# A change to a kernel

A Trainium2 kernel in raw Bass. Each change is traced through the code before it is run; then its result is given, and at the end why.

## The inputs

From the reference program:

~~~python
D_MODEL = 2048
BATCH = 1
SEQ = 256
DEPTH = 2
MIX_WIDTH = D_MODEL
A_HEAD_DIM = 64
A_WIDTH = 3 * D_MODEL // 8
A_Q_HEADS = A_WIDTH // A_HEAD_DIM
A_KV_HEADS = A_Q_HEADS // 3
A_GROUP = A_Q_HEADS // A_KV_HEADS
A_KV_WIDTH = A_KV_HEADS * A_HEAD_DIM
WINDOW = 128
ATTN_BLOCK = 128
ROPE_THETA = 500000.0
ROT_DIM = A_HEAD_DIM // 4
B_WIDTH = D_MODEL // 4
B_CONV_WIDTH = 31
C_HEAD_DIM = 128
C_HEADS = (MIX_WIDTH - A_WIDTH - B_WIDTH) // C_HEAD_DIM
C_WIDTH = C_HEADS * C_HEAD_DIM
C_CONV_WIDTH = 4
CHUNK = 64
EPS = 1e-6
MAX_POS_OFFSET = 4096
COL_SPLITS = (A_WIDTH, A_KV_WIDTH, A_KV_WIDTH, A_WIDTH,
              2 * B_WIDTH, B_WIDTH,
              3 * C_WIDTH, C_HEADS, C_HEADS, C_WIDTH)
IN_COLS = sum(COL_SPLITS)
EXPAND = 2
D_INNER = EXPAND * D_MODEL
PLE_DIM = 256
N_MIXERS = 2
POOL_WINDOWS = (2, 4, 8, 16)
N_POOL_GROUPS = len(POOL_WINDOWS)
POOL_GROUP_DIM = D_INNER // N_POOL_GROUPS
LRU_HEADS = 16
LRU_BLOCK = D_INNER // LRU_HEADS
CONV_WIDTH = 4
def setup_inputs(seed=0):
    out = dict(first_inputs(seed))
    for name, value in second_inputs(seed + 1).items():
        if name != "x":
            out[name + "_2"] = value
    return out
def setup_inputs(seed=0):
    import zlib
    import numpy as np
    out = dict(_drawn_inputs(seed))
    spreads = {}
    factors = {'norm_w': 2.894,
     'q_norm_w': 8.0,
     'k_norm_w': 8.0,
     'sinks': 18.051,
     'b_conv_b': 5.075,
     'b_ln_w': 8.0,
     'b_ln_b': 8.0,
     'b_pw_b': 6.482,
     'c_onorm_w': 5.056,
     'conv_b_2': 26.952,
     'lru_ba_2': 194.001,
     'lru_bx_2': 64.0,
     'g_ple_in_2': 32.84,
     'g_pre_2': 6.934,
     'g_post_2': 8.0,
     'pool_b_2': 8.0,
     'pool_scale_2': 8.0,
     'lru_wa_2': 4.732,
     'g_ple_out_2': 8.0}
    for name, (base, spread) in spreads.items():
        noise = np.random.default_rng([zlib.crc32(name.encode()), seed]).standard_normal(out[name].shape)
        drawn = base * np.exp(spread * noise) if base else spread * noise
        out[name] = __import__('jax').numpy.asarray(drawn.astype(out[name].dtype))
    for name, factor in factors.items():
        out[name] = (out[name] * factor).astype(out[name].dtype)
    return out
~~~

## The kernel

This version passes the check below. Parts that the changes do not touch are left out, as marked.

~~~python
import numpy as np
import concourse.bass as bass
from concourse import mybir
from contextlib import ExitStack
F32 = mybir.dt.float32
F32R = mybir.dt.float32r
I32 = mybir.dt.int32
ALU = mybir.AluOpType
ACT = mybir.ActivationFunctionType
AX = mybir.AxisListType
T = 256
NRAW = 5
# ... lines 13 to 16 left out
PIECES = (1, 1, 1, 1, 2, 2, 2, 2, 2, 2)
NP = len(PIECES)
LNEXP = "natural_log_exp_and_others"
SEMS = ("warm", "head", "near", "tab", "pos", "xt0", "xt1", "xt2", "xt3", "xt4", "xt5", "xt6", "xt7", "xt8", "xt9", "w0", "w1", "w2", "w3", "w4", "saved", "back", "gpost0", "gpost1", "gpost2", "gpost3", "gple", "pT", "out",
        "chunk", "half", "norm_p", "dn_p", "cf_p", "at_p",
        "hi", "ev_a", "norm_a", "dn_a", "cf_a", "at_a", "y_a", "u_a", "step_a", "post_a",
        "lo", "ev_v", "norm_v", "dn_v", "cf_v", "at_v", "y_v", "x_v", "uc_v", "d_v", "z_v", "step_v", "post_v")
def piece(i):
    return range(sum(PIECES[:i]), sum(PIECES[:i + 1]))
def plan():
# ... lines 27 to 30 left out
    for i in range(NP):
        ch.append(("w_in", 0, piece(i)[0], PIECES[i], 2048, 512))
# ... lines 33 to 100 left out
def const_columns():
# ... lines 102 to 115 left out
    c["ones"] = np.ones((128, 128))
# ... lines 117 to 132 left out
def table_order():
    first = ["eps", "norm_w", "ones", "ident", "invf", "b_conv_w", "b_conv_b", "c_conv_w", "c_a_log", "c_dt_bias"]
# ... lines 135 to 155 left out
    def to(self, name, *key):
        return self.sem[name], self.at[name, key] if self.final else 1
# ... lines 158 to 168 left out
    def wait_ge(self, sem, value):
        if self.seen.get(id(sem), 0) < value:
            self.seen[id(sem)] = value
            self.e.wait_ge(sem, value)
def rest(n):
    for _ in range(n):
# ... lines 175 to 190 left out
def program(nc, wall, tab, pos_d, pT_d, xin, xT_d, gpost_d, gplo_d, xsave, out):
# ... lines 192 to 197 left out
    with ctx:
# ... lines 199 to 216 left out
        SQ0 = over("SQ0", 4096, [128, 16, 256])
# ... lines 218 to 226 left out
        up, to = K.up, K.to
# ... lines 228 to 257 left out
        ident, ones = tbl("ident"), tbl("ones")
        NH, NM = AT["ones"] + 128, AT["c_dt_bias"] + 12
# ... lines 260 to 299 left out
        def hl_of(n, kt):
            return ("norm_v", n, "hl", kt | 1 if n in (1, 2) and kt < 12 else kt)
# ... lines 302 to 325 left out
        def load_x(e, i):
            ks = piece(i)
            e.dma_start(X0[:, ks.start:ks.stop, :], xT_d[:, 256 * ks.start:256 * ks.stop].rearrange(
                "p (k t) -> p k t", t=256)).then_inc(*up(f"xt{i}", by=16))
        def sync(e, w):
            K_slot = [0]
            off = 0
            for c, (name, l, k0, nk, c0, n) in enumerate(chunks):
                if c == NP + 4:
                    e.dma_start(TB[:, NM:], tab[:, NM:]).then_inc(*up("tab", by=16))
                if c == NP:
# ... lines 337 to 346 left out
                if 1 < c < NP:
# ... lines 348 to 354 left out
        def tensor(e, w):
# ... lines 356 to 358 left out
            def mm(o, l, r, start=True, stop=True):
                return e.matmul(o, l, r, start=start, stop=stop, skip_group_check=True)
# ... lines 361 to 380 left out
            class Group:
# ... lines 382 to 386 left out
                def feed(self, kts=None, col=0, half=None, hi_first=False):
                    c = here["c"]
                    name, l, k0, nk, c0, n = chunks[c]
                    if c in split_no:
# ... lines 391 to 393 left out
                        if not hi_first:
# ... lines 395 to 401 left out
                    for kl, kt in enumerate(kts):
                        for r in () if hi_first else self.ready(kt):
                            w.wait_ge(*to(*r))
                        x = self.src(kt)
# ... lines 406 to 412 left out
                        if hi_first:
                            passes = ((hi, x[0]), (lo, x[0]), (hi, x[1]))
                            w.wait_ge(*to("norm_a", 0, "hh", kt))
                        for n_p, (wt, s) in enumerate(passes):
                            if hi_first and n_p:
                                for r in ((("lo", c),), self.ready(kt))[n_p - 1]:
# ... lines 419 to 422 left out
                            if self.mode == "wide":
                                for j in range(4):
                                    i = mm(self.bank[j][:, 512 - s.shape[1]:512], wt[:, kl, 128 * j:128 * j + 128], s,
                                           start=first, stop=last)
                            elif self.mode == "cm":
                                for j in range(self.ncols // 128):
                                    i = mm(self.bank[j // 2][:, 256 * (j % 2):256 * (j % 2) + 256],
                                           wt[:, kl, col + 128 * j:col + 128 * j + 128], s,
                                           start=first and j % 2 == 0, stop=last)
                            else:
                                for j in range(2):
                                    i = mm(self.bank[j][:, 0:self.ncols], s[:, 128 * j:128 * j + 128],
                                           wt[:, kl, col:col + self.ncols], start=first, stop=last)
                            if end and half is None:
                                i.then_inc(*up("chunk", c))
                            elif end:
                                i.then_inc(*up("half", *half))
                        self.done += 1
                        for _ in range(4 * (kl + 1) // nk - 4 * kl // nk):
                            pump()
                    if half is None:
                        here["c"] += 1
                def halves(self, l):
                    c = here["c"]
                    name, _, k0, nk, c0, n = chunks[c]
                    hi, lo = (v[:, i, 0:nk * n].rearrange("p (k n) -> p k n", k=nk)
                              for v, i in ((WH, split_no[c] % NSPL), (WL, c % NRAW)))
                    w.wait_ge(*to("lo", c))
                    for j in range(2):
                        for kl in range(nk):
                            x = self.src(k0 + kl)
                            for n_p, (wt, s) in enumerate(((lo, x[:, 0]), (hi, x[:, 1]), (hi, x[:, 0]))):
                                i = mm(self.bank[j][:, 0:n], s[:, 128 * j:128 * j + 128], wt[:, kl], start=False,
                                       stop=(kl == nk - 1 and n_p == 2))
                        i.then_inc(*(up("chunk", c) if j else up("half", "t0", l)))
                    self.done += nk
                    here["c"] += 1
                    for _ in range(4):
                        pump()
                def all(self):
                    while self.done < self.nk:
                        self.feed()
            def from_h(kt):
                return H[:, kt]
            def from_y(kt):
                return YC[:, kt - 10] if 10 <= kt < 14 else H[:, kt]
            def proj(n, ncols, mode="cm"):
                Group(from_h, lambda kt: [hl_of(n, kt)], ncols, mode, 16).all()
            def turn(n, i, *ready):
                both = [side(("norm", n, k), ("norm_a", n, "xt", k + 1) if n in (1, 2) and i < 3 else
                             ("norm_v", n, "hl", k + 1)) for k in (4 * i, 4 * i + 2)]
                if n < 3 or i:
                    w.wait_ge(*to(*ready))
                for t in range(2):
                    if n >= 3 and i == 0:
                        w.wait_ge(*(to(*ready) if t else to("x_v", "first", ready[1], ready[2])))
                    for k, b in zip((4 * i, 4 * i + 2), both):
                        for j in range(2):
                            c = 128 * (k + j)
                            o = e.transpose(b[:, 256 * j + 128 * t:256 * j + 128 * t + 128], X[:, t, c:c + 128], ident)
                        if t:
# ... lines 484 to 496 stand in the diff
                b = side(("norm", 0, "sm"), ("norm_v", 0, "sm"))
                for t in range(2):
                    o = e.transpose(b[:, 128 * t:128 * t + 128], RBT[:, 128 * t:128 * t + 128], ident)
                o.then_inc(*up("norm_p", 0, "sm"))
            def opening(n, *steps, mode="cm"):
                def factors():
                    yield from rest(13 if n == 4 else 11)
                    b = side(("norm", n, "rb"), ("norm_v", n, "rb"))
                    w.wait_ge(*to("norm_v", n, "diag"))
                    mm(b[:, 0:256], ones, SM[:, 704:960]).then_inc(*up("norm_p", n, "rb"))
                    yield
                g = Group(from_h, lambda kt: [hl_of(n, kt)], 512, mode, 16)
                if mode != "tm":
                    begin(factors())
                for k in range(4):
                    g.feed()
                    if k < len(steps):
                        turn(n, *steps[k])
            def decays(l):
                yield from rest(12)
                w.wait_ge(*to("dn_v", l, "g"))
                b = side(("dn", l, "gc"), ("dn_v", l, "gc"))
                mm(b[:, 0:12], tbl("cum"), gs[:, 12:24])
                mm(b[:, 16:28], ones, gs[:, 12:24], start=False).then_inc(*up("dn_p", l, "gc"))
                for k in range(3):
                    b = side(("dn", l, "eg", k), ("dn_v", l, "di", k), ("dn_a", l, "eg", k))
                    for j in range(4):
                        u = 4 * k + j
                        i = mm(b[:, 128 * j:128 * j + 128], gs[:, 12 + u:13 + u].to_broadcast([128, 128]),
                               tbl("cum"), start=(j == 0))
                    i.then_inc(*up("dn_p", l, "eg", k))
            def delta_net(l):
                yield from rest(21 + 8)
                sq = sc(0, 3072)
                w.wait_ge(*to("dn_a", l, "sq"))
                for k in range(6):
                    b = side(("dn", l, "ss", k), ("dn_a", l, "ln", k))
                    mm(b, ones, sq[:, 512 * k:512 * k + 512]).then_inc(*up("dn_p", l, "ss", k))
                yield from rest(11)
                for k in range(3):
                    b = side(("dn", l, "bt", k), ("dn_v", l, "kb", k))
                    for j in range(4):
                        u = 4 * k + j
                        i = mm(b[:, 128 * j:128 * j + 128], gs[:, u:u + 1].to_broadcast([128, 128]), ident,
                               start=(j == 0))
                    i.then_inc(*up("dn_p", l, "bt", k))
                yield from rest(8)
                for k in range(3):
                    for which, rhs_ in (("kk", KB), ("kq", CQ)):
                        b = side(("dn", l, which, k), ("dn_v", l, which, k))
                        w.wait_ge(*to("dn_v", l, "kb", 2))
                        for j in range(4):
                            us = slice(128 * (4 * k + j), 128 * (4 * k + j) + 128)
                            i = mm(b[:, 128 * j:128 * j + 128], CK[:, us], rhs_[:, us], start=(j == 0))
                        i.then_inc(*up("dn_p", l, which, k))
# ... lines 552 to 563 left out
                for k in range(2):
                    b = side(("dn", l, "tu", k), ("dn_a", l, "tu", k))
                    w.wait_ge(*to("dn_v", l, "uu", 1 + k))
                    for rows, at, near, wide, first in blocks(k):
                        i = mm(b[rows, at], UU[rows, wide], ident[rows, rows], start=first)
# ... lines 569 to 580 left out
                def upper_of_lower(m):
                    for k in range(2):
                        b = side(("dn", l, "tr", m, k), ("dn_a", l, "u", m, k))
                        if m == 64:
                            for rows, at, near, wide, first in blocks(k):
                                i = mm(b[rows, at], TC[rows, near], ident[rows, rows], start=first)
# ... lines 587 to 592 left out
                for m in LEVELS[:-1]:
# ... lines 594 to 599 left out
                    if m == 4:
                        for k in range(2):
                            for rows, at, near, wide, first in blocks(k):
                                i = mm(bs[k][rows, at], DS[rows, wide], TC[rows, near], start=first)
                            i.then_inc(*up("dn_p", l, "x", m, k))
                    else:
                        for q in range(6):
                            for k, rows in enumerate((lo, hi)):
                                for u in (2 * q, 2 * q + 1):
                                    wide = slice(128 * u + 64 * k, 128 * u + 64 * k + 64)
                                    i = mm(bs[k][(lo, hi)[u % 2], 64 * q:64 * q + 64], DS[rows, wide],
# ... lines 611 to 620 left out
                    for u in range(12):
                        for r, rows in enumerate((lo, hi)):
                            if m == 4:
                                i = mm(bs[u // 6][rows, 64 * (u % 6):64 * (u % 6) + 64],
# ... lines 625 to 628 left out
                            else:
                                held, there = by_head(r, u)
                                i = mm(bs[u % 2][rows, 64 * (u // 2):64 * (u // 2) + 64], UC[held, there],
# ... lines 632 to 636 left out
                for k in range(2):
                    b = side(("dn", l, "x", 128, k), ("dn_v", l, "x", 128, k))
                    for u in range(6 * k, 6 * k + 6):
                        i = mm(b[hi, 64 * (u % 6):64 * (u % 6) + 64], DS[lo, 128 * u + 64:128 * u + 128],
# ... lines 641 to 644 left out
                for k in range(2):
# ... lines 646 to 648 left out
                    for u in range(6 * k, 6 * k + 6):
                        i = mm(b[lo, 64 * (u % 6):64 * (u % 6) + 64], XC[hi, 64 * u:64 * u + 64],
# ... lines 651 to 654 left out
                for k in range(3):
                    b = side(("dn", l, "uv", k), ("dn_a", l, "uv", k))
                    for j in range(4):
                        us = slice(128 * (4 * k + j), 128 * (4 * k + j) + 128)
                        i = mm(b[:, 128 * j:128 * j + 128], UU[:, us], RV[:, us], start=(j == 0))
                    i.then_inc(*up("dn_p", l, "uv", k))
                for k in range(2):
                    b = side(("dn", l, "wk", k), ("dn_a", l, "wk", k))
                    for h in range(3 * k, 3 * k + 3):
                        us = slice(256 * h + 128, 256 * h + 256)
                        i = mm(b[:, 128 * (h % 3):128 * (h % 3) + 128], RW[:, us], UU[:, us], start=(h % 3 == 0))
# ... lines 666 to 670 left out
                for k in range(2):
                    b = side(("dn", l, "kv", k), ("dn_a", l, "s", k))
                    for h in range(3 * k, 3 * k + 3):
                        i = mm(b[:, 128 * (h % 3):128 * (h % 3) + 128], KD[:, of(0, h)], U2[:, of(0, h)],
                               start=(h % 3 == 0))
                    i.then_inc(*up("dn_p", l, "kv", k))
                for k in range(2):
                    b = side(("dn", l, "o", 0, k), ("dn_a", l, "o", 0, k))
                    for h in range(3 * k, 3 * k + 3):
                        i = mm(b[:, 128 * (h % 3):128 * (h % 3) + 128], U2[:, of(0, h)], DI[:, of(0, h)],
# ... lines 681 to 684 left out
                for k in range(2):
                    b = side(("dn", l, "ws", k), ("dn_v", l, "vn", k))
                    for h in range(3 * k, 3 * k + 3):
                        i = mm(b[:, 128 * (h % 3):128 * (h % 3) + 128], WT[:, of(1, h)], SS[:, 128 * h:128 * h + 128],
# ... lines 689 to 692 left out
                for k in range(2):
                    b = side(("dn", l, "o", 1, k), ("dn_a", l, "o", 1, k))
                    for h in range(3 * k, 3 * k + 3):
                        o = b[:, 128 * (h % 3):128 * (h % 3) + 128]
                        hs = slice(128 * h, 128 * h + 128)
                        mm(o, SS[:, hs], CQ[:, of(1, h)], start=(h % 3 == 0), stop=False)
                        i = mm(o, VN[:, hs], DI[:, of(1, h)], start=False)
# ... lines 700 to 702 left out
                for k in range(3):
                    b = side(("dn", l, "on", k), ("dn_a", l, "on", k))
                    mm(b, ones, DI[:, 512 * k:512 * k + 512]).then_inc(*up("dn_p", l, "on", k))
            def conformer(l):
# ... lines 707 to 709 left out
                for m in range(4):
                    i = mm(b[:, 0:256], ones, ACC[:, m, :], start=(m == 0), stop=(m == 3))
# ... lines 712 to 714 left out
                w.wait_ge(*to("cf_a", l, "sq"))
                for m in range(4):
                    i = mm(b[:, 0:256], ones, CFT[:, 256 * m:256 * m + 256], start=(m == 0), stop=(m == 3))
                i.then_inc(*up("cf_p", l, "var"))
                yield
            def attention(l):
# ... lines 721 to 727 left out
                    b = side(("at", l, "qt", k), ("at_a", l, "qt", k))
                    for j in range(2):
                        n = 2 * k + j
                        for t in range(2):
                            src = q4[:, t, 2 * n:2 * n + 2, :].rearrange("p a d -> p (a d)") if n < 6 else \
                                kr[:, t, n - 6, :, :].rearrange("p r d -> p (r d)")
                            i = e.transpose(b[:, 256 * j + 128 * t:256 * j + 128 * t + 128], src, ident)
                    i.then_inc(*up("at_p", l, "qt", k))
                yield from rest(3)
                def scores(q):
                    w.wait_ge(*to("at_a", l, "qt", 4))
                    for h in range(4 * q, 4 * q + 4):
                        b = side(("at", l, "s", h), ("at_v", l, "s", h))
                        b0 = 64 * (h % 2)
                        mm(b[:, 0:128], qt[b0:b0 + 64, h // 2, 0:128], kt2[b0:b0 + 64, h // 3, 0:128])
                        mm(b[:, 128:384], qt[b0:b0 + 64, h // 2, 128:256], kt2[b0:b0 + 64, h // 3, 0:256],
                           start=False).then_inc(*up("at_p", l, "s", h))
                def turned(q):
                    w.wait_ge(*to("at_v", l, "p", q))
                    for n in range(3 * q, 3 * q + 3):
                        b = side(("at", l, "turn", n), ("at_a" if n % 2 else "at_v", l, "turn", n))
                        for j in range(4):
                            u = 4 * n + j
                            i = e.transpose(b[:, 128 * j:128 * j + 128], AP_[:, 128 * u:128 * u + 128], ident)
                        i.then_inc(*up("at_p", l, "turn", n))
                scores(0)
                yield from rest(8)
                scores(1)
                yield from rest(3)
                turned(0)
                yield from rest(5)
                scores(2)
                yield from rest(2)
                turned(1)
                yield from rest(7)
                turned(2)
                yield from rest(3)
                av = AV.rearrange("p (t d) -> p t d", t=2)
                s3 = AS.rearrange("p (h c) -> p h c", h=12)
                w.wait_ge(*to("at_a", l, "turn", 7))
                w.wait_ge(*to("at_v", l, "turn", 8))
                for n in range(3):
                    b = side(("at", l, "av", n), ("at_v", l, "av", n))
                    for j in range(2):
                        for q in range(2):
                            h = 4 * n + 2 * j + q
                            o = b[64 * q:64 * q + 64, 256 * j:256 * j + 256]
                            vs = slice(64 * (h // 3), 64 * (h // 3) + 64)
                            mm(o[:, 0:128], av[:, 0, vs], s3[:, h, 0:128], start=(j == 0))
                            mm(o[:, 128:256], av[:, 0, vs], s3[:, h, 128:256], start=False, stop=False)
                            i = mm(o[:, 128:256], av[:, 1, vs], s3[:, h, 256:384], start=False)
                    i.then_inc(*up("at_p", l, "av", n))
                yield
            def block1(l):
                if l:
# ... lines 783 to 790 stand in the diff
                dc = begin(decays(l), first=True)
                for _ in range(3):
                    proj(l, 512)
                finish(dc)
                dn = begin(delta_net(l), first=True)
                proj(l, 512)
                proj(l, 256)
                proj(l, 512)
                proj(l, 256)
                proj(l, 512)
                proj(l, 512, "tm")
                proj(l, 512, "tm")
                finish(dn)
                att = begin(attention(l))
                proj(l, 512)
                finish(cf)
                Group(lambda kt: ACC[:, kt, :], lambda kt: [("cf_a", l, "silu")], 512, "cm", 4).all()
                proj(l, 256)
                def mk():
                    return Group(from_y, lambda kt: [("y_v", l, kt - kt % 2)], 512, "tm", 16)
                ga, gb = mk(), mk()
                for g in (ga, gb):
                    for _ in range(3):
                        g.feed()
                finish(att)
                ga.all()
                gb.all()
                n, g16 = l + 1, 20 * l + 16
                gc = mk()
                gc.feed()
                turn(n, 0, "ev_v", g16)
                gc.feed()
                turn(n, 1, "ev_v", g16 + 1)
                gc.all()
                gd = mk()
                for k in SOON:
                    gd.feed()
                    if k == 0:
                        turn(n, 2, "ev_v", g16 + 2)
            def out_part(l, g, halves=1):
                if l == 0:
                    def ready(kt):
                        return [("y_v", "pool", g, (kt - 8 * g) // 4)]
                else:
                    def ready(kt):
                        n = 2 * g + (kt - 8 * g) // 4
                        return [("y_v", "lru", n, (kt % 4) // 2 if n == 7 else 0)]
                for hf in range(halves):
                    for i in range(4):
                        Group(lambda kt: YS[:, kt - 8 * g], ready, 512, "tm",
                              8 // halves).all()
            def pool_layer():
                assert here["g"] + 1 == POOL_G[0]
                def load_u(g):
                    if g:
                        proj(2, 512, "wide")
                    else:
                        opening(2, (3, "ev_v", 39))
                    proj(2, 512, "wide")
                load_u(0)
                for g in range(4):
                    proj(2, 512, "wide")
                    proj(2, 512, "wide")
                    if g > 0:
                        out_part(0, g - 1)
                    for i in range(2):
                        Group(lambda kt: D[:, kt], lambda kt: [("d_v", g, kt // 4)], 512, "wide",
                              8).all()
# ... lines 859 to 861 left out
            def lru_layer():
                def gates(n):
# ... lines 864 to 870 left out
                    for k0 in (0, 4):
                        wt = W[:, c % NRAW, :].rearrange("p (k n) -> p k n", k=8)[:, k0:k0 + 4, :]
                        for kl in range(2):
                            for h in range(2):
                                for j in range(2):
                                    i = mm(bank(g, k0 // 2 + h)[:, 256 * j:256 * j + 256],
# ... lines 877 to 883 left out
                    for _ in range(4):
# ... lines 885 to 889 left out
                for n in range(8):
                    if n < 7:
                        proj(4, 512, "wide")
                        proj(4, 512, "wide")
# ... lines 894 to 898 left out
                proj(4, 512, "wide")
                out_part(1, 3, halves=2)
            def post(l, n):
                for i in range(4):
                    g = Group(lambda kt: (PTH[:, kt], PTL[:, kt]), lambda kt: [("d_v", "pT", l)], 512, "tm", 2)
                    g.feed(kts=range(2), col=512 * (i % 2), half=None if i == 1 or i == 3 else (l, i))
# ... lines 905 to 907 left out
                for i in range(2):
                    proj(n, 512, "tm")
                g = Group(from_h, lambda kt: [hl_of(n, kt)], 512, "tm", 16)
                for _ in range(3):
                    g.feed()
                g.halves(l)
            w.wait_ge(*to("warm"))
            for i in range(WARM):
                mm(PS[:, 3968:4096], RBT[:, 0:128], RBT[:, 128:256])
# ... lines 917 to 922 left out
        def scalar(e, w):
# ... lines 924 to 942 left out
            def tick(again=False):
                if not again:
                    high(here["c"] + NSPL - 1)
                    here["c"] += 1
                for _ in range(4):
                    pump()
            def group(n):
                for _ in range(n):
                    tick()
# ... lines 952 to 954 left out
            def sumsq(sid, i, scratch, v, ready):
                if i == 0 and sid > 1:
                    w.wait_ge(*to("norm_v", "sum", sid - 1))
# ... lines 958 to 960 left out
                for t in range(2):
                    act(scratch, v[:, t, 512 * i:512 * i + 512], ACT.Square, "norm_a", "ss", sid, i, t,
                        accum_out=SM[:, 4 * t + i:4 * t + i + 1])
            def rstd(sid, o):
                w.wait_ge(*to("norm_v", "sum", sid))
                act(o, SM[:, 8:10], ACT.Ln, scale=1.0 / 2048, bias=tb("eps"))
                act(o, o, ACT.Exp, "norm_a", "rstd", sid, scale=-0.5, bias=0.0)
# ... lines 968 to 972 left out
            def skip(n):
                for _ in range(n):
                    tick()
# ... lines 976 to 979 left out
            def turned(n, k, dst, *name):
                w.wait_ge(*to("norm_p", n, k))
                for j in range(2):
                    act(dst[:, k + j, :], sbank("norm", n, k)[:, 256 * j:256 * j + 256], ACT.Copy,
                        "norm_a", n, *name, k + j, scale=TB[:, gain[n] + k + j:gain[n] + k + j + 1], lag=j)
# ... lines 985 to 989 left out
            def entry(n):
                def upper_of(k, after):
                    w.wait_ge(*to("chunk", free_h[n, after]))
                    act(HH[:, k:k + 2, :], XT[:, k:k + 2, :], ACT.Copy, "norm_a", n, "hh", k + 1)
# ... lines 994 to 1052 left out
            def delta_net(l):
                yield from rest(21)
                act(sc(0, 3072), sc(4662, 3072), ACT.Square, "dn_a", l, "sq")
# ... lines 1056 to 1116 left out
            def conformer(l, g):
# ... lines 1118 to 1128 left out
                act(CFT, ACC.rearrange("p m c -> p (m c)"), ACT.Square, "cf_a", l, "sq")
# ... lines 1130 to 1140 left out
            def attention(l):
# ... lines 1142 to 1144 left out
                act(SQ, QK, ACT.Square, "at_a", l, "sq")
# ... lines 1146 to 1191 left out
            def block1(l):
                if l:
                    tick()
# ... lines 1195 to 1197 left out
                    tick()
                    e.dma_start(xs_d, X[:, :, :]).then_inc(*up("saved", l, by=16))
                else:
                    for i in range(NP):
                        if i < NSPL - 1:
                            high(i)
                        else:
                            tick()
# ... lines 1206 to 1208 left out
                        ks = piece(i)
                        for k in ks:
                            act(HH[:, k, :], X0[:, k, :], ACT.Copy, "norm_a", 0, "hh", k,
                                scale=TB[:, gain[0] + k:gain[0] + k + 1])
                        act(SQ0[:, ks.start:ks.stop, :], X0[:, ks.start:ks.stop, :], ACT.Square, "norm_a", 0, "sq", i)
                    tick()
                    tick()
                    w.wait_ge(*to("norm_p", 0, "rb"))
                    act(RBT[:, :], sbank("norm", 0, "rb")[:, 0:256], ACT.Ln, scale=1.0 / 2048, bias=tb("eps"))
                    act(RBT[:, :], RBT[:, :], ACT.Exp, "norm_a", 0, "rb", scale=-0.5, bias=0.0)
                if l:
                    tick()
                skip(1)
                cf = begin(conformer(l, skip(4)))
                if not l:
                    w.wait_ge(*to("norm_v", "rope"))
                    act(ROPE, ROPE, ACT.Sin, "norm_a", "rope")
                if not l:
                    w.wait_ge(*to("norm_v", 0, "sm"))
# ... lines 1228 to 1263 left out
                for _ in range(6):
                    tick()
# ... lines 1266 to 1268 left out
                for _ in range(4):
                    tick()
# ... lines 1271 to 1301 left out
            def pool_layer():
                def windows(g, i):
                    for _ in range(3):
# ... lines 1305 to 1311 left out
                def load_u(g):
                    for i in range(2):
                        if (g, i) == (0, 0):
                            tick()
# ... lines 1316 to 1318 left out
                            tick()
                            load_pt(0)
                            tick()
# ... lines 1322 to 1355 left out
            def lru_layer():
# ... lines 1357 to 1369 left out
                def chain(n):
# ... lines 1371 to 1377 left out
                    for k, c_ in enumerate(cut):
# ... lines 1379 to 1383 left out
                        act(SQ2[:, c_], R[:, c_], ACT.Square, "step_a", "sq", n, k)
# ... lines 1385 to 1398 left out
                tick()
# ... lines 1400 to 1402 left out
                tick()
# ... lines 1404 to 1439 left out
                for n in range(8):
# ... lines 1441 to 1450 left out
                    tick()
# ... lines 1452 to 1463 left out
            def post(l, n):
                rstd(3 + 4 * l, SM[:, 12:14])
                for i in range(4):
                    tick(again=i in (0, 2))
# ... lines 1468 to 1485 left out
                for k in range(2):
                    tick()
# ... lines 1488 to 1494 left out
                def square(i, t):
                    w.wait_ge(*to("post_v", "m", l, i, t))
                    act(JUNK, E[:, t, 512 * i:512 * i + 512], ACT.Square, "norm_a", "ss", 5 + 4 * l, i, t,
                        accum_out=SM[:, 4 * t + i:4 * t + i + 1])
                for i in range(3):
# ... lines 1500 to 1502 left out
                    if i == 0:
                        w.wait_ge(*to("norm_v", "sum", 4 + 4 * l))
# ... lines 1505 to 1522 left out
        def vector(e, w):
# ... lines 1524 to 1534 left out
            def tt(o, a, b, op, *sig, lag=0):
                before(lag)
                e.tensor_tensor(o, a, b, op).then_inc(*after(sig))
# ... lines 1538 to 1546 left out
            def copy(o, a, *sig, lag=0):
                before(lag)
                e.tensor_copy(o, a).then_inc(*after(sig))
            def reduce(o, a, op, *sig, lag=0):
                before(lag)
                e.tensor_reduce(o, a, AX.X, op).then_inc(*after(sig))
            def recip(o, a, *sig):
                before()
                e.reciprocal(o, a).then_inc(*after(sig))
            def zero(o, *sig):
                before()
                e.memset(o, 0.0).then_inc(*after(sig))
            def low(c):
                if c >= NCH or c not in split_no:
                    return
                s, m = split_no[c], chunks[c][3] * chunks[c][5]
                w.wait_ge(*to("hi", c))
                e.tensor_tensor(WL[:, c % NRAW, 0:m], W[:, c % NRAW, 0:m], WH[:, s % NSPL, 0:m].bitcast(F32),
                                ALU.subtract).then_inc(*up("lo", c))
            def tick(again=False):
                if not again:
                    low(here["c"] + NSPL - 1)
                    here["c"] += 1
                for _ in range(4):
                    pump()
            def group(n):
                for _ in range(n):
                    tick()
                here["g"] += 1
                w.wait_ge(*to("chunk", here["c"] - 1))
                return here["g"] - 1
            def group_ahead(n):
                for _ in range(n - 1):
                    tick()
                w.wait_ge(*to("chunk", here["c"]))
                here["c"] += 1
                for _ in range(4):
                    pump()
                here["g"] += 1
                return here["g"] - 1
            def total(sid):
                w.wait_ge(*to("norm_a", "ss", sid, *((2, 1) if sid in (5, 9) else (3, 1))))
                if sid > 1:
                    w.wait_ge(*to("norm_a", "rstd", sid - 1))
                reduce(SM[:, 8:10], SM[:, 0:8].rearrange("p (t g) -> p t g", t=2), ALU.add, "norm_v", "sum", sid)
            gain = {0: AT["norm_w"], 1: AT["norm_w"] + 16, 2: AT["g_pre_2"], 3: AT["g_ple_in_2"],
                    4: AT["g_pre_2"] + 16, 5: AT["g_ple_in_2"] + 16}
            def lower(n, i):
                for k in range(4 * i, 4 * i + 4):
                    w.wait_ge(*to("norm_a", n, "hh", k | 1))
                    stt(HL[:, k, :], sbank("norm", n, k - k % 2)[:, 256 * (k % 2):256 * (k % 2) + 256],
                        TB[:, gain[n] + k:gain[n] + k + 1], HH[:, k, :].bitcast(F32), ALU.mult, ALU.subtract,
                        "norm_v", n, "hl", k, lag=k % 4)
            def lower_x(i):
                for j, k in enumerate(piece(i)):
# ... lines 1602 to 1607 stand in the diff
                    tt(HL[:, k:k + 2, :], XT[:, k:k + 2, :], HH[:, k:k + 2, :].bitcast(F32), ALU.subtract,
                       "norm_v", n, "hl", k + 1)
                yield from rest(5)
                for k in (0, 2):
                    lower_of(k)
                    yield
                yield from rest(2)
                lower_of(4)
                yield from rest(4)
                for k in (6, 8):
                    lower_of(k)
                    yield
                yield
                lower_of(10)
                yield
            def first_opening():
# ... lines 1624 to 1630 stand in the diff
                w.wait_ge(*to("chunk", here["c"] - 1))
                return here["g"] - 1
            def opening(n, sid):
                tick()
                if n == 4:
                    lower(n, 2)
                    tick()
                if n:
                    lower(n, 3)
                total(sid)
                w.wait_ge(*to("norm_a", "rstd", sid))
                for t in range(2):
                    ts(DIAG[:, t, :], ident, SM[:, 10 + t:11 + t], None, ALU.mult, None,
                       *(("norm_v", n, "diag") if t else ()), lag=t)
                for _ in range(1 if n == 4 else 2):
                    tick()
                w.wait_ge(*to("norm_p", n, "rb"))
                copy(RBT[:, :], sbank("norm", n, "rb")[:, 0:256], "norm_v", n, "rb")
                tick()
                here["g"] += 1
                w.wait_ge(*to("chunk", here["c"] - 1))
                return here["g"] - 1
            def scaled(dst, g, nb=2):
                for b in range(nb):
                    tt(dst(b), pair(bank(g, b)), rb(2), ALU.mult, *(("ev_v", g) if b == nb - 1 else ()), lag=b)
            def summed(dst, g):
                w.wait_ge(*to("ev_a", g))
                for b in range(2):
                    tt(dst(b), dst(b), sums(g, b, 1), ALU.add, lag=b)
                for b in range(2):
                    tt(dst(b), dst(b), rb(2), ALU.mult, *(("ev_v", g) if b else ()), lag=1)
            def rope_tables():
                posf, ang, kk = SM[:, 12:14], SM[:, 16:32], SM[:, 32:48]
                w.wait_ge(*to("near"))
                w.wait_ge(*to("pos"))
                copy(posf, POSI[:, 0:2])
                for t in range(2):
                    ts(ang[:, 8 * t:8 * t + 8], tbl("invf", 8), posf[:, t:t + 1], None, ALU.mult, None)
                C1, C2 = 6.28125, float(np.float32(2 * np.pi - 6.28125))
                C3 = float(np.float32(2 * np.pi - 6.28125 - float(np.float32(2 * np.pi - 6.28125))))
                MAGIC = 12582912.0
                lim = 3.1415925
                for shift, add, dst in ((0.0, 0.0, ROPE[:, 0:16]), (0.25, float(np.float32(np.pi / 2)), ROPE[:, 16:32])):
                    ts(kk, ang, float(1 / (2 * np.pi)), shift, ALU.mult, ALU.add)
                    ts(kk, kk, MAGIC, None, ALU.add, None)
                    ts(kk, kk, -MAGIC, None, ALU.add, None)
                    stt(dst, kk, -C1, ang, ALU.mult, ALU.add)
                    stt(dst, kk, -C2, dst, ALU.mult, ALU.add)
                    stt(dst, kk, -C3, dst, ALU.mult, ALU.add)
                    ts(dst, dst, add, lim, ALU.add, ALU.min)
                    ts(dst, dst, -lim, None, ALU.max, None, *(("norm_v", "rope") if shift else ()))
            def softplus(o, x, s, n, *ready):
                e_, z, q = s[:, 0:n], s[:, n:2 * n], s[:, 2 * n:3 * n]
                w.wait_ge(*to(*ready))
                ts(z, e_, 2.0, None, ALU.add, None)
# ... lines 1686 to 1690 left out
                for k in (15, 13, 11, 9, 7, 5, 3):
                    stt(e_, e_, 1.0 / k, q, ALU.add, ALU.mult)
                yield
                stt(e_, e_, 1.0, z, ALU.add, ALU.mult)
                ts(e_, e_, 2.0, None, ALU.mult, None)
                stt(o, x, 0.0, e_, ALU.max, ALU.add)
            def taps(l, i, n):
# ... lines 1698 to 1700 left out
                for k in range(3):
                    for m in range(n):
                        wk = TB[:, wo + 18 * k + 4 * i + m:wo + 18 * k + 4 * i + m + 1]
                        end = ("dn_v", l, "tap", i) if k == 2 and m == n - 1 else ()
                        stt(CT[:, 4 * i + m, :], RAW[:, 4 * i + m, k:k + 256], wk, CT[:, 4 * i + m, :], ALU.mult,
                            ALU.add, *end, lag=n - 1 if k else m)
                        yield
            bt, gcs, gls, kdw = gs[:, 0:12], gs[:, 36:48], gs[:, 48:60], gs[:, 72:84]
            def decays(l):
                w.wait_ge(*to("dn_a", l, "th"))
                ts(bt, gs[:, 84:96], 0.5, 0.5, ALU.mult, ALU.add, "dn_v", l, "beta")
                w.wait_ge(*to("tab"))
                a3 = gs[:, 132:144].rearrange("p (h t) -> p h t", h=6)
                tt(a3, a3, row("c_dt_bias", l).unsqueeze(2).to_broadcast([128, 6, 2]), ALU.add, "dn_v", l, "adt")
# ... lines 1715 to 1731 left out
            def delta_net(l):
# ... lines 1733 to 1749 left out
                for k in range(3):
# ... lines 1751 to 1757 left out
                    tt(quad(UU[:, cs]), quad(UU[:, cs]), ident.unsqueeze(1).to_broadcast([128, 4, 128]), ALU.add,
# ... lines 1759 to 1779 left out
                for m in LEVELS[:-1]:
# ... lines 1781 to 1786 left out
                    for k in range(2):
# ... lines 1788 to 1792 left out
                        tt(v, v, six(sbank("dn", l, "t", m, k)), ALU.add, "dn_v", l, "t", m, k, lag=k)
# ... lines 1794 to 1816 left out
            def conformer(l):
# ... lines 1818 to 1821 left out
                ts(yb, yb, 0.5, 0.5, ALU.mult, ALU.add)
# ... lines 1823 to 1825 left out
                for k in range(30):
                    for m in range(4):
                        wk = TB[:, wo + 4 * k + m:wo + 4 * k + m + 1]
                        end = ("cf_v", l, "taps") if k == 29 and m == 3 else ()
                        stt(ACC[:, m, :], HB[:, m, k:k + 256], wk, ACC[:, m, :], ALU.mult, ALU.add, *end,
# ... lines 1831 to 1836 left out
                stt(ACC, sbank("cf", l, "mu")[:, 0:256].unsqueeze(1).to_broadcast([128, 4, 256]), -1.0 / 512, ACC,
                    ALU.mult, ALU.add, "cf_v", l, "mu")
# ... lines 1839 to 1842 left out
            def attention(l):
                qk3 = QK.rearrange("p (n d) -> p n d", d=64)
                w.wait_ge(*to("at_a", l, "sq"))
                reduce(sm[:, 0:32], SQ.rearrange("p (n d) -> p n d", d=64), ALU.add, "at_v", l, "ss")
# ... lines 1847 to 1861 left out
                w.wait_ge(*to("norm_a", "rope"))
# ... lines 1863 to 1867 left out
                tt(x2, r4[2], r4[3], ALU.add, lag=1)
# ... lines 1869 to 1877 left out
                def scores(q):
                    hs = slice(4 * q, 4 * q + 4)
                    for h in range(4 * q, 4 * q + 4):
                        w.wait_ge(*to("at_p", l, "s", h))
                        stt(s3[:, h, :], sbank("at", l, "s", h)[:, 0:384], 0.125, tbl("amask", 384), ALU.mult, ALU.add,
# ... lines 1883 to 1889 left out
                def weights(q):
                    hs = slice(4 * q, 4 * q + 4)
                    w.wait_ge(*to("at_a", l, "es", q))
                    tt(den[:, :, hs], den[:, :, hs], es[:, :, hs], ALU.add)
# ... lines 1894 to 1933 left out
            def block1(l):
# ... lines 1935 to 1941 left out
                if not l:
                    w.wait_ge(*to("norm_p", 0, "sm"))
                    copy(SM[:, 10:12], sbank("norm", 0, "sm")[:, 0:256:128], "norm_v", 0, "sm")
# ... lines 1945 to 1975 left out
                for m in range(4):
                    stt(Y[:, 6 + m, :], bank(g, m // 2)[:, 256 * (m % 2):256 * (m % 2) + 256],
                        tb("b_pw_b", 4 * l + m), Y[:, 6 + m, :], ALU.add, ALU.mult, *(("ev_v", g) if m == 3 else ()),
                        lag=m)
                scaled(lambda b: Y[:, 4:6, :], group(2), 1)
                def add_x(i, g):
                    w.wait_ge(*to("back", l))
                    for t in range(2):
                        v = X[:, t, 512 * i:512 * i + 512]
                        tt(v, v, bank(g, t), ALU.add, *(("ev_v", g) if t else ()), lag=t)
# ... lines 1986 to 1988 left out
                for _ in range(6):
                    tick()
# ... lines 1991 to 2001 left out
            def out_part(l, g, halves=1):
                for hf in range(halves):
                    if halves == 2 and hf:
                        finish(here["last"])
                    for i in range(4):
# ... lines 2007 to 2012 left out
                        if g:
                            for t in range(2):
                                tt(O[:, t, cs], O[:, t, cs], bank(gi, t), ALU.add, *(("ev_v", gi) if t else ()), lag=t)
# ... lines 2016 to 2019 left out
                        if final:
                            w.wait_ge(*to("norm_a", "ss", 3 + 4 * l, i, 1))
# ... lines 2022 to 2024 left out
            def pool_layer():
                def windows(g, i):
                    src, k = PU, 1
                    for s in range(g + 1):
                        dst = (PA, PB)[s % 2]
                        tt(dst[:, :, 16:272], src[:, :, 16:272], src[:, :, 16 - k:272 - k], ALU.add)
# ... lines 2031 to 2065 left out
                for g in range(4):
# ... lines 2067 to 2074 left out
                    for i in range(2):
                        gi = group(2)
                        finish(here["z"])
                        for j in range(4):
                            n = 4 * i + j
                            w.wait_ge(*to("ev_a", gi))
                            stt(MIX[:, j, :], bank(gi, j)[:, 256:512], tb("pool_b_2", 8 * g + n), MIX[:, j, :],
                                ALU.add, ALU.add, lag=j)
# ... lines 2083 to 2090 left out
            def lru_layer():
                wo = AT["conv_w_2"]
                def conv(n):
# ... lines 2094 to 2096 left out
                    for k in range(3):
                        yield from rest(4)
                        for m in range(4):
                            i = 4 * n + m
                            wk = TB[:, wo + 32 * k + i:wo + 32 * k + i + 1]
                            stt(ucv[:, m, :], RAWL[:, m, k:k + 256], wk, ucv[:, m, :], ALU.mult, ALU.add,
                                *(("uc_v", n) if k == 2 and m == 3 else ()), lag=3 if k else m)
                def chain(n, gi):
# ... lines 2105 to 2113 left out
                    for k, c_ in enumerate(cut):
                        w.wait_ge(*to("step_a", "sq", n, k))
                        stt(TA[:, c_], SQ2[:, c_], 1.0, TA[:, c_], ALU.add, ALU.mult)
# ... lines 2117 to 2119 left out
                    for k, c_ in enumerate(cut):
                        w.wait_ge(*to("step_a", "rt", n, k))
                        tt(IG[:, c_], IG[:, c_], TA[:, c_], ALU.mult)
                        for j in range(m * k, m * (k + 1)):
                            js = slice(256 * j, 256 * j + 256)
                            before(j - m * k)
                            e.tensor_tensor_scan(TA[:, js], R[:, js], IG[:, js], 0.0, ALU.mult, ALU.add).then_inc(
# ... lines 2127 to 2149 left out
                for n in range(8):
# ... lines 2151 to 2161 left out
                    tick()
# ... lines 2163 to 2171 left out
            def post(l, n):
                w.wait_ge(*to("norm_a", "rstd", 3 + 4 * l))
                for i in range(4):
                    cs = slice(512 * i, 512 * i + 512)
                    for t in range(2):
                        stt(X[:, t, cs], O[:, t, cs], SM[:, 12 + t:13 + t], X[:, t, cs], ALU.mult, ALU.add,
                            *(("x_v", "mid", l, i) if t else ("x_v", "first", "mid", l) if i == 0 else ()),
                            lag=min(2 * i + t, 3))
                for _ in range(4):
                    pump()
                for i in range(3):
# ... lines 2183 to 2186 left out
                    for _ in range(4):
# ... lines 2188 to 2190 left out
                for _ in range(2):
                    tick()
# ... lines 2193 to 2203 left out
                def gained(i, t):
                    v = E[:, t, 512 * i:512 * i + 512]
                    if i < 3:
                        w.wait_ge(*to("norm_a", "ss", 5 + 4 * l, i, t))
# ... lines 2208 to 2214 left out
                for _ in range(4):
                    tick()
# ... lines 2217 to 2222 left out
                w.wait_ge(*to("norm_a", "rstd", 5 + 4 * l))
                for i in range(4):
# ... lines 2225 to 2227 left out
                    for t in range(2):
                        stt(X[:, t, cs], E[:, t, cs], SM[:, 12 + t:13 + t], X[:, t, cs], ALU.mult, ALU.add,
# ... lines 2230 to 2244 left out
        for f, _ in engines:
# ... lines 2246 to 2249 left out
        def _(e):
            sync(e, Waits(e))
        @block.tensor
        def _(e):
            tensor(e, Waits(e))
        @block.vector
        def _(e):
            vector(e, Waits(e))
        @block.scalar
        def _(e):
            scalar(e, Waits(e))
def kernel(**inputs):
# ... lines 2262 to 2269 left out
    total = sum(128 * nk * n for _, _, _, nk, _, n in ch)
# ... lines 2271 to 2302 left out
~~~

## The check

Each version is built for the chip and then run in the instruction-level simulator with its race detector on. The run must end, and the outputs must be finite and agree with the reference within bounds. A version can fail by a data race, a semaphore race, a deadlock, NaN or inf, wrong values, a read of memory that it has not written, or a refusal by the build. The simulator fills memory that was never written with NaN and refuses most reads of bytes that still belong to an earlier tile.

## Change 1, to the kernel above

~~~diff
--- before.py
+++ after.py
@@ -484,13 +484,16 @@
                             o.then_inc(*up("norm_p", n, k))
             def first_opening():
                 g = Group(from_h, lambda kt: [hl_of(0, kt)], 512, "cm", 16)
+                for _ in range(NP):
+                    g.feed(hi_first=True)
+                g = Group(from_h, lambda kt: [hl_of(0, kt)], 512, "cm", 16)
+                g.feed()
                 b = side(("norm", 0, "rb"), ("norm_a", 0, "rb"))
-                for i in range(NP):
-                    g.feed(hi_first=True)
-                    w.wait_ge(*to("norm_a", 0, "sq", i))
-                    for k in piece(i):
-                        o = mm(b[:, 0:256], ones, SQ0[:, k, :], start=(k == 0), stop=(k == 15))
+                w.wait_ge(*to("norm_v", 0, "sq"))
+                for k in range(2):
+                    o = mm(b[:, 0:256], ones, SQ0[:, k, :], start=(k == 0), stop=(k == 1))
                 o.then_inc(*up("norm_p", 0, "rb"))
+                g.all()
             def factors():
                 w.wait_ge(*to("near"))
                 w.wait_ge(*to("norm_a", 0, "rb"))
@@ -783,8 +786,9 @@
                     opening(1, (3, "ev_v", 19))
                 else:
                     first_opening()
-                proj(l, 512)
-                if l == 0:
+                if l:
+                    proj(l, 512)
+                else:
                     factors()
                 cf = begin(conformer(l))
                 proj(l, 268, "tm")
@@ -1602,6 +1606,9 @@
                     w.wait_ge(*to("norm_a", 0, "hh", k))
                     stt(HL[:, k, :], X0[:, k, :], TB[:, gain[0] + k:gain[0] + k + 1], HH[:, k, :].bitcast(F32),
                         ALU.mult, ALU.subtract, "norm_v", 0, "hl", k, lag=j)
+            def add_squares(k, n, i):
+                w.wait_ge(*to("norm_a", 0, "sq", i))
+                tt(SQ0[:, 0:n, :], SQ0[:, 0:n, :], SQ0[:, k:k + n, :], ALU.add)
             def entry(n):
                 def lower_of(k):
                     w.wait_ge(*to("norm_a", n, "hh", k + 1))
@@ -1624,7 +1631,13 @@
                 for i in range(NSPL - 1, NP):
                     tick()
                     lower_x(i)
-                for _ in range(3):
+                    if i in (5, 7):
+                        add_squares(4 * i - 16, 4, i)
+                tick()
+                add_squares(12, 4, 9)
+                pairs = SQ0[:, 0:2, :]
+                tt(pairs, pairs, SQ0[:, 2:4, :], ALU.add, "norm_v", 0, "sq")
+                for _ in range(2):
                     tick()
                 here["g"] += 1
                 w.wait_ge(*to("norm_a", 0, "rb"))
~~~

### Trace

1. Hunks in order.
- Tensor `first_opening`: ten `hi_first` feeds run first, then a second `Group` and one feed. Then two ones-matmuls over SQ0[:, 0:2] go into the `("norm", 0, "rb")` side bank behind a wait on ("norm_v", 0, "sq"), then `g.all()`.
- Tensor `block1`: for l == 0 the separate `proj(l, 512)` goes, and `factors()` stays.
- Vector: a new helper `add_squares(k, n, i)` waits on ("norm_a", 0, "sq", i) and adds SQ0[k:k+n] into SQ0[0:n].
- Vector `first_opening`: `add_squares` runs inside the loop at i = 5 and 7, once more after one tick, then a pair add signals ("norm_v", 0, "sq"). The three ticks become one plus two.

2. Chunk accounting on the tensor queue. Before, one group consumed the NP = 10 chunks and `proj(l, 512)` then built a group with 16 kts and ran `.all()`. Now the second `Group(from_h, ..., 512, "cm", 16)` is fed once and finished by `g.all()`, whose loop is `while self.done < self.nk`. The same chunks are consumed in the same order, and `proj` is skipped only when l is 0. The count closes on `if l: proj(l, 512)`.

3. Can the new wait on the tensor queue hang? The tensor reaches the wait after feeding chunk 10. That feed needs hi and lo of chunk 10. The vector's loop ticks go up to i = 9; `low(here["c"] + NSPL - 1)` then makes lo for chunk 9 at the last trip and chunk 10 at the tick after the loop. That tick stands before `add_squares(12, 4, 9)`, so lo 10 does not depend on the new signal. On the scalar queue, sq 9 comes inside the piece loop, before its two ticks and before `w.wait_ge(*to("norm_p", 0, "rb"))`. The first of those two ticks gives hi 10. The start line of the vector loop depends on NSPL, whose value is left out, but trips 5 and 7 are the ones named by the change. No cycle shows in these lines: vector sq comes before tensor rb, tensor rb before scalar rb, and scalar rb before the vector's wait on it.

4. The matmul pair: `start=(k == 0), stop=(k == 1)` covers k = 0 and 1. The output is 256 columns in one bank, and the increment is on the second matmul. The operands ones and SQ0 are the same buffers as before, so their legality is unchanged. The PSUM group is well formed: the first matmul clears the bits and the second accumulates.

5. The vector adds: `tt` calls `before(lag)` with lag 0, then `e.tensor_tensor(...)`. The body of `before` is left out. The operands are SBUF fp32, with the output exactly equal to the first input, SQ0[:, 0:n, :], and the second input is disjoint for k at least n. In the last add, SQ0[0:2] and SQ0[2:4] are disjoint too. These forms are legal for VectorE.

6. Now the indices. PIECES = (1,1,1,1,2,2,2,2,2,2). The pieces are: 0 to 3 are k-tiles 0 to 3; piece 4 is tiles 4, 5; piece 5 is 6, 7; piece 6 is 8, 9; piece 7 is 10, 11; piece 8 is 12, 13; piece 9 is 14, 15. The scalar writes `SQ0[:, ks.start:ks.stop, :]` for each piece and signals sq i afterwards.

7. Trip i = 5: `add_squares(4 * i - 16, 4, i)` gives k = 4, n = 4. It reads SQ0[4:8] after sq 5. Scalar increments come on completion and ACT runs its queue in FIFO order, so tiles 0 to 7 are present. That trip is right.

8. Trip i = 7: 4 * 7 - 16 = 12. The call is `add_squares(12, 4, 7)`, which reads SQ0[12:16] after a wait on sq 7 only. Sq 7 covers tiles up to 11. Tiles 12 and 13 are written by piece 8 and tiles 14 and 15 by piece 9, both later on the scalar queue. Is there anything else that orders those writes against this read?

9. For the write to precede the read, the vector would have to have waited on something from piece 8 or 9. Before the add at trip 7 it has done `low` for chunk 7 at most, `lower_x(7)` (hh 10 and 11) and sq 7. In the scalar's order, all hh of piece 7 and sq 7 precede sq 8. So no wait covers SQ0[12:16].

10. For the read to precede the write, the scalar would have to wait on the vector's add. Its piece loop does a tick with `high`, then the copies and the square. The wait inside `high` is left out. If it is on an older chunk's matmuls, as WH slot reuse would require, those matmuls need lo and hl from the vector. The newest of those that matter, lo 5 and hl 7, are issued before the add in trip 7. The add itself carries no named signal until the final pair add. Lines 1206 to 1208 are left out and might hold only a wait for the load, which says nothing about the vector's add. So the two accesses have no order in the printed lines.

11. What values follow? The tile sum becomes tiles 0 to 3, plus 4 to 7, plus 12 to 15 read early, plus 12 to 15 again by `add_squares(12, 4, 9)`. Tiles 8 to 11 are never added. At trip 7 the bytes of 12 to 15 are most likely still unwritten, since the scalar needs another piece's split, copies and square first. NaN would then enter SQ0[0:4], then RBT, and through it the output. Even where the scalar ran ahead, the mean square would be wrong.

12. Third add, k = 12, after sq 9: the tiles are all written then, and it is ordered by that wait. The last pair add folds 4 tiles to 2, then the matmul folds 2. Those are sound in form.

13. Weighing. The fault is one index: 12 at trip 7 where only tiles up to 11 are covered by the wait. The unordered read of SQ0[12:16] against the scalar's squares of pieces 8 and 9 is present on every schedule, so the race detector is expected to name it. NaN from unwritten bytes is the likely accompaniment and could be reported instead; wrong values would remain after both. The forecast is a failure, a data race first.

Verdict before the run: it fails with a data race (chance of passing: 3 in 100).

### Result

The version read memory that it had not written, or went out of bounds.

~~~text
RuntimeError: Attempt to read data for sbuf tensor SQ0_53 (id: 19) accessed memory that's uninitialized
~~~

## Trying a fix

Steps 8 and 11 already found it: SQ0_53 is the buffer read by `add_squares(4 * i - 16, 4, i)`, which at i = 7 gives k = 12, so tiles 12 to 15 are read after sq 7, before pieces 8 and 9 are squared. The index must be 4 at trip 5 and 8 at trip 7.

~~~diff
--- before.py
+++ after.py
@@ -1633,5 +1633,5 @@
                     lower_x(i)
                     if i in (5, 7):
-                        add_squares(4 * i - 16, 4, i)
+                        add_squares(2 * i - 6, 4, i)
                 tick()
                 add_squares(12, 4, 9)
~~~

`2 * i - 6` gives 4 and 8, the first tiles of the four that pieces 4 and 5, then 6 and 7, cover. With k = 12 after sq 9, all sixteen tiles are added once, each behind its own wait. No count or semaphore changes. The remaining risk is a fault hidden by the early stop, such as a later reuse of the SQ0 space or a wait in the left-out lines; the trace finds no cycle in the printed ones. Chance of passing: 88 in 100.

The patched version passed the check.

The run confirms that the read before its write is gone and that no other fault stood behind it in the check; the patched version was not run on a chip. The patch cures the fault: offsets 4, 8 and 12 fold in every tile once. It gives up nothing of the change, since the adds keep their trips and waits and no order is added.

## Why change 1 failed

The deciding rule is in the code: the slice an add reads must lie within what the signals awaited so far cover. Before the change that held by construction, because the tensor waited on ("norm_a", 0, "sq", i) and then read only the tiles of `piece(i)`. The change works the offset out apart from the piece, by a formula that fits one of its two trips.

A chip would be harmed: tiles 8 to 11 never enter the sum, and the slots of 12 to 15 are added twice, the first time with whatever bytes they then hold (not run).

The trace in hindsight. Steps 6 to 9 found the real index. The error is in step 11's "NaN would then enter SQ0[0:4]", where the run stops at the read itself, and in step 13's "so the race detector is expected to name it", with "NaN from unwritten bytes is the likely accompaniment". Step 11 itself judged that the bytes "are most likely still unwritten", yet no step asked what the check does on a first read of such bytes. The check lists "a read of memory that it has not written" as a failure of its own, so NaN need not travel to an output.

The printed order pointed to it beforehand. The wait on sq 7 is met as soon as piece 7 is squared, while the scalar still has a `tick()`, two copies and a square to do for piece 8, then the same for piece 9. Ranking should have put that read first, with the missing order as its cause.

The patched version passed with the offset alone changed, which agrees with steps 2 and 3 on the chunk count and the absence of a cycle, and with step 4 on the matmul flags.

To carry over. When partial sums are folded in as pieces arrive, evaluate the offset at every trip and compare its slice with the tiles of the awaited piece and of the pieces that its signal is ordered after. Check also that the slices together take in every tile once. If a slice lies beyond the covered tiles and nothing else orders the read, it races with their writes; in a buffer filled for the first time, a consumer running ahead of its producer reads unwritten bytes.
